# Storage of the norm-gain diagonals used to form the token-major normed rows in layer 1

A Trainium2 kernel in raw Bass, reviewed for correctness before it was run.

## The reference

~~~python
import jax
import jax.numpy as jnp
from jax import lax
import numpy as np
D_MODEL = 1024
BATCH = 1
SEQ = 256
DEPTH = 2
DEC_BATCH = 8
DEC_SEQ = 8
PAST_LEN = 2048
PAGE_SIZE = 128
N_META = 16
MIX_WIDTH = D_MODEL
POOL_WIDTH = MIX_WIDTH // 2
CONV_WIDTH = MIX_WIDTH - POOL_WIDTH
POOL_WINDOWS = (2, 4, 8, 16)
N_POOL_GROUPS = len(POOL_WINDOWS)
POOL_GROUP = POOL_WIDTH // N_POOL_GROUPS
POOL_BUF = max(POOL_WINDOWS) - 1
CONV_KERNEL = 31
CONV_BUF = CONV_KERNEL - 1
IN_COLS = POOL_WIDTH + 2 * CONV_WIDTH
D_FF = ((8 * D_MODEL // 3 + 255) // 256) * 256
N_EXPERTS = 8
TOP_K = 2
EXPERT_FF = 7 * D_MODEL // 2
N_DENSE = (DEPTH + 1) // 2
N_MOE = DEPTH // 2
RMS_EPS = 1e-6
LN_EPS = 1e-5
kernel_name = 'hybrid_pool_conformer_conv_decoder_step'
def _rmsnorm(x, g):
    xf = x.astype(jnp.float32)
    y = xf * lax.rsqrt(jnp.mean(xf * xf, axis=-1, keepdims=True) + RMS_EPS)
    return (y * g.astype(jnp.float32)).astype(x.dtype)
def _layernorm(x, g, b):
    xf = x.astype(jnp.float32)
    mu = jnp.mean(xf, axis=-1, keepdims=True)
    var = jnp.mean(jnp.square(xf - mu), axis=-1, keepdims=True)
    y = (xf - mu) * lax.rsqrt(var + LN_EPS)
    return (y * g.astype(jnp.float32) + b.astype(jnp.float32)).astype(x.dtype)
def _pool_mixer(u_past, u_new, start_pos, w_grp, scale):
    n_past = u_past.shape[1]
    ext = jnp.concatenate([u_past.astype(u_new.dtype), u_new], axis=1)
    length = ext.shape[1]
    cs = jnp.cumsum(ext.astype(jnp.float32), axis=1)
    cs0 = jnp.pad(cs, ((0, 0), (1, 0), (0, 0)))
    rows = jnp.arange(n_past, length)
    pos = start_pos + rows
    pooled = []
    for g, win in enumerate(POOL_WINDOWS):
        ch = slice(g * POOL_GROUP, (g + 1) * POOL_GROUP)
        lo = jnp.maximum(rows + 1 - win, 0)
        s = cs0[:, rows + 1, ch] - cs0[:, lo, ch]
        cnt = jnp.minimum(pos + 1, win).astype(jnp.float32)
        pooled.append(s / cnt[None, :, None])
    pooled = jnp.concatenate(pooled, axis=-1) - u_new.astype(jnp.float32)
    b, t, _ = u_new.shape
    pg = pooled.astype(u_new.dtype).reshape(b, t, N_POOL_GROUPS, POOL_GROUP)
    out = jnp.einsum('btgc,gcd->btgd', pg, w_grp).reshape(b, t, POOL_WIDTH) * scale
    return out, ext[:, length - POOL_BUF:]
def _conv_module(a_past, z, dw_w, dw_b, ln_g, ln_b, pw_w):
    v = z[..., :CONV_WIDTH] * jax.nn.sigmoid(z[..., CONV_WIDTH:])
    ext = jnp.concatenate([a_past.astype(v.dtype), v], axis=1)
    y = lax.conv_general_dilated(
        ext, dw_w[:, None, :].astype(v.dtype), window_strides=(1,), padding='VALID',
        dimension_numbers=('NWC', 'WIO', 'NWC'), feature_group_count=CONV_WIDTH) + dw_b
    y = jax.nn.silu(_layernorm(y, ln_g, ln_b))
    return y @ pw_w, ext[:, ext.shape[1] - CONV_BUF:]
def _swiglu(x, wg, wu, wd):
    return (jax.nn.silu(x @ wg) * (x @ wu)) @ wd
def _moe(x, router_w, wg, wu, wd):
    b, t, d = x.shape
    xf = x.reshape(b * t, d)
    logits = (xf @ router_w).astype(jnp.float32)
    top_val, top_idx = lax.top_k(logits, TOP_K)
    gates = jax.nn.softmax(top_val, axis=-1)
    combine = jnp.sum(jax.nn.one_hot(top_idx, N_EXPERTS, dtype=jnp.float32) * gates[..., None], axis=1)
    y = jnp.zeros((b * t, d), jnp.float32)
    for e in range(N_EXPERTS):
        y = y + combine[:, e:e + 1] * _swiglu(xf, wg[e], wu[e], wd[e]).astype(jnp.float32)
    return y.astype(x.dtype).reshape(b, t, d)
def _trunk(h, pool_pasts, conv_pasts, pool_start, norm1_g, w_in, pool_w, pool_scale, conv_dw_w, conv_dw_b,
           conv_ln_g, conv_ln_b, conv_pw_w, w_out, norm2_g, ffn_w_gate, ffn_w_up, ffn_w_down,
           router_w, moe_w_gate, moe_w_up, moe_w_down):
    new_pool, new_conv = [], []
    for l in range(DEPTH):
        hn = _rmsnorm(h, norm1_g[l])
        u = hn @ w_in[l]
        pool_out, pool_buf = _pool_mixer(pool_pasts[l], u[..., :POOL_WIDTH], pool_start, pool_w[l], pool_scale[l])
        conv_out, conv_buf = _conv_module(conv_pasts[l], u[..., POOL_WIDTH:], conv_dw_w[l], conv_dw_b[l],
                                          conv_ln_g[l], conv_ln_b[l], conv_pw_w[l])
        h = h + jnp.concatenate([pool_out, conv_out], axis=-1) @ w_out[l]
        hn = _rmsnorm(h, norm2_g[l])
        if l % 2 == 0:
            i = l // 2
            h = h + _swiglu(hn, ffn_w_gate[i], ffn_w_up[i], ffn_w_down[i])
        else:
            i = l // 2
            h = h + _moe(hn, router_w[i], moe_w_gate[i], moe_w_up[i], moe_w_down[i])
        new_pool.append(pool_buf)
        new_conv.append(conv_buf)
    return h, jnp.stack(new_pool), jnp.stack(new_conv)
def setup_inputs(seed: int = 0) -> dict:
    key = jax.random.key(seed)
    ks = jax.random.split(key, 24)
    f32 = jnp.float32
    def nrm(k, shape, scale):
        return jax.random.normal(k, shape, f32) * scale
    return {
        'x_prompt': nrm(ks[0], (BATCH, SEQ, D_MODEL), 1.0),
        'x_sample': nrm(ks[1], (DEC_BATCH, DEC_SEQ, D_MODEL), 1.0),
        'state_pool': nrm(ks[2], (DEPTH, DEC_BATCH, POOL_BUF, POOL_WIDTH), 1.0),
        'state_conv': nrm(ks[3], (DEPTH, DEC_BATCH, CONV_BUF, CONV_WIDTH), 0.5),
        'meta_tokens': nrm(ks[4], (N_META, D_MODEL), 1.0),
        'norm1_g': 1.0 + nrm(ks[5], (DEPTH, D_MODEL), 0.02),
        'w_in': nrm(ks[6], (DEPTH, D_MODEL, IN_COLS), D_MODEL ** -0.5),
        'pool_w': nrm(ks[7], (DEPTH, N_POOL_GROUPS, POOL_GROUP, POOL_GROUP), POOL_GROUP ** -0.5),
        'pool_scale': 1.0 + nrm(ks[8], (DEPTH, POOL_WIDTH), 0.02),
        'conv_dw_w': nrm(ks[9], (DEPTH, CONV_KERNEL, CONV_WIDTH), CONV_KERNEL ** -0.5),
        'conv_dw_b': nrm(ks[10], (DEPTH, CONV_WIDTH), 0.02),
        'conv_ln_g': 1.0 + nrm(ks[11], (DEPTH, CONV_WIDTH), 0.02),
        'conv_ln_b': nrm(ks[12], (DEPTH, CONV_WIDTH), 0.02),
        'conv_pw_w': nrm(ks[13], (DEPTH, CONV_WIDTH, CONV_WIDTH), CONV_WIDTH ** -0.5),
        'w_out': nrm(ks[14], (DEPTH, MIX_WIDTH, D_MODEL), MIX_WIDTH ** -0.5),
        'norm2_g': 1.0 + nrm(ks[15], (DEPTH, D_MODEL), 0.02),
        'ffn_w_gate': nrm(ks[16], (N_DENSE, D_MODEL, D_FF), D_MODEL ** -0.5),
        'ffn_w_up': nrm(ks[17], (N_DENSE, D_MODEL, D_FF), D_MODEL ** -0.5),
        'ffn_w_down': nrm(ks[18], (N_DENSE, D_FF, D_MODEL), D_FF ** -0.5),
        'router_w': nrm(ks[19], (N_MOE, D_MODEL, N_EXPERTS), D_MODEL ** -0.5),
        'moe_w_gate': nrm(ks[20], (N_MOE, N_EXPERTS, D_MODEL, EXPERT_FF), D_MODEL ** -0.5),
        'moe_w_up': nrm(ks[21], (N_MOE, N_EXPERTS, D_MODEL, EXPERT_FF), D_MODEL ** -0.5),
        'moe_w_down': nrm(ks[22], (N_MOE, N_EXPERTS, EXPERT_FF, D_MODEL), EXPERT_FF ** -0.5),
        'final_norm_g': 1.0 + nrm(ks[23], (D_MODEL,), 0.02),
    }
def reference(x_prompt, x_sample, state_pool, state_conv, meta_tokens, norm1_g, w_in, pool_w, pool_scale,
              conv_dw_w, conv_dw_b, conv_ln_g, conv_ln_b, conv_pw_w, w_out, norm2_g, ffn_w_gate, ffn_w_up,
              ffn_w_down, router_w, moe_w_gate, moe_w_up, moe_w_down, final_norm_g):
    weights = (norm1_g, w_in, pool_w, pool_scale, conv_dw_w, conv_dw_b, conv_ln_g, conv_ln_b, conv_pw_w,
               w_out, norm2_g, ffn_w_gate, ffn_w_up, ffn_w_down, router_w, moe_w_gate, moe_w_up, moe_w_down)
    b = x_prompt.shape[0]
    meta = jnp.broadcast_to(meta_tokens[None].astype(x_prompt.dtype), (b, N_META, D_MODEL))
    hp = jnp.concatenate([meta, x_prompt], axis=1)
    zp = jnp.zeros((DEPTH, b, 0, POOL_WIDTH), x_prompt.dtype)
    zc = jnp.zeros((DEPTH, b, CONV_BUF, CONV_WIDTH), x_prompt.dtype)
    hp, new_pool_p, new_conv_p = _trunk(hp, zp, zc, 0, *weights)
    y_prompt = _rmsnorm(hp[:, N_META:], final_norm_g)
    hs, new_pool_s, new_conv_s = _trunk(x_sample, state_pool, state_conv, PAST_LEN - POOL_BUF, *weights)
    y_sample = _rmsnorm(hs, final_norm_g)
    return (y_prompt, y_sample, new_pool_p, new_conv_p, new_pool_s, new_conv_s)
_drawn_inputs = setup_inputs
def setup_inputs(seed=0):
    import zlib
    import numpy as np
    out = dict(_drawn_inputs(seed))
    spreads = {}
    factors = {}
    for name, (base, spread) in spreads.items():
        noise = np.random.default_rng([zlib.crc32(name.encode()), seed]).standard_normal(out[name].shape)
        drawn = base * np.exp(spread * noise) if base else spread * noise
        out[name] = jnp.asarray(drawn.astype(out[name].dtype))
    for name, factor in factors.items():
        out[name] = (out[name] * factor).astype(out[name].dtype)
    return out
~~~

## The kernel before

This version failed with a data race:

~~~text
RaceCondition: Single-core race (core 0)
WRITE(act_s) without proper synchronization with prior op READ(pool_ext) which is Pool instruction #138, but this WRITE is only synchronized with Pool instructions through #133.
Prior Instruction I-1163 :  PL TensorCopy wait:S[pool_step]>=121 out=[dt.float32@z_set+672:[[1344, 128], [1, 120]]] in=[dt.float32@pool_ext_set+1237:[[1884, 128], [23, 8], [1, 15]]]  update:S[pool_step]++1
Current Instruction I-2237 : ACT Activation out=[dt.float32@act_s_set:[[512, 128], [1, 128]]] in=[dt.float32@ident_set:[[128, 128], [1, 128]], 0, dt.float32@params_set+28:[[312, 128], [1, 1]], 0] func=ActivationFunctionType.Copy  update:S[gain_done]++1
~~~

Parts that the change does not touch are left out, as marked.

~~~python
from contextlib import ExitStack
import concourse.bass as bass
from concourse import mybir
F32 = mybir.dt.float32
F32R = mybir.dt.float32r
I32 = mybir.dt.int32
U32 = mybir.dt.uint32
ALU = mybir.AluOpType
ACT = mybir.ActivationFunctionType
AX = mybir.AxisListType
ds = bass.ds
P = 128
MM_BANKS = 6
RAW = 6
SPLIT = 3
SLOT = 2048
RSQRT_SEED = float(0x5F1FFFF9)
def hybrid_trunk(nc, x_prompt, x_sample, state_pool, state_conv, meta_tokens, norm1_g, w_in, pool_w,
                 pool_scale, conv_dw_w, conv_dw_b, conv_ln_g, conv_ln_b, conv_pw_w, w_out, norm2_g,
                 ffn_w_gate, ffn_w_up, ffn_w_down, router_w, moe_w_gate, moe_w_up, moe_w_down,
                 final_norm_g, y_prompt, y_sample, pool_p, conv_p, pool_s, conv_s):
    D = x_prompt.shape[2]
    SEQ, META = x_prompt.shape[1], meta_tokens.shape[0]
    DB, DS = x_sample.shape[0], x_sample.shape[1]
    L = w_in.shape[0]
    PW = state_pool.shape[3]
    CW = state_conv.shape[3]
    PB, CB = state_pool.shape[2], state_conv.shape[2]
    TAPS = conv_dw_w.shape[1]
    FF = ffn_w_gate.shape[2]
    NE = router_w.shape[2]
    EF = moe_w_gate.shape[3]
    KD = D // P
    TP = META + SEQ
    T = TP + DB * DS
    TT = T // 3
    KC = CW // P
    NG = PW // P
    NFT = FF // P
    WINDOWS = [2 << g for g in range(NG)]
    assert (L, KD, KC, NG, T % 3) == (2, 8, 4, 4, 0) and TT <= P
    PSEG, CSEG = PB + TP, CB + TP
    PS1, CS1 = PB + DS, CB + DS
    PEXT, CEXT = PSEG + DB * PS1, CSEG + DB * CS1
    HB = DB // 2
    WIN_ORDER = [2, 4, 3, 5, 1, 0]
    POOL_ORDER = (2, 3, 0, 1)
    PE_TILES, DVE_TILE = (0, 2, 3), 1
    Y_ORDER = (1, 0, 2, 3)
    DIAG_TAPS = SLOT // P
    VAR_AT = (6, 5)
    WARM = (12, 10)
    WARM_ROUTE = 4
    ROWS_AT = 3
    PE_TAPS = (TAPS, TAPS, TAPS - 1)
    DIAG_PARTS = [[(0, DIAG_TAPS), (DIAG_TAPS, n)] for n in PE_TAPS]
    N_DIAG = 2 * len(PE_TILES)
    W_AT, D_AT = (0, 1, 2, 5, 6, 11), (3, 4, 7, 8, 9, 10)
    S_POOL_W, S_PW, S_OUT = 12, 13, 14
    ACT_DIAG = (0, 1, 5)
    MIX_SLOTS = 12 + N_DIAG
    DOWN_PARTS = [[6, 6, 5, 5], [6, 6, 5, 5], [8, 8, 6], [8, 8, 6]]
    FFN_BASE = MIX_SLOTS
    N_GU = 2 * (FF // 256)
    DOWN_BASE = FFN_BASE + N_GU
    MIX_BASE = [0, DOWN_BASE + sum(len(x) for x in DOWN_PARTS)]
    MOE_BASE = MIX_BASE[1] + MIX_SLOTS
    NJ = EF // 512
    ES = 6 * NJ
    assert ES % RAW == 0
    CHUNKS = NE + 6
# ... lines 72 to 79 left out
    HALF_DONE = (5, KD - 1)
    STATE_AFTER = 3
    GROUP = {}
# ... lines 83 to 106 left out
    N_GROUPS = len(GROUP)
    xg = nc.dram_tensor("xg", (CHUNKS * P, D), F32, kind="Internal").ap()
    obuf = nc.dram_tensor("obuf", ((CHUNKS + 1) * P, D), F32, kind="Internal").ap()
    last_row = nc.dram_tensor("last_row", (T,), F32, kind="Internal").ap()
    xg_chunks = xg.rearrange("(c p) d -> c p d", p=P)
    obuf_chunks = obuf.rearrange("(c p) d -> c p d", p=P)
    with ExitStack() as ctx:
        def sem(name):
            return ctx.enter_context(nc.semaphore(name))
        def sb(name, shape, dt=F32, at=ctx):
            return at.enter_context(nc.sbuf_tensor(name, shape, dt))
# ... lines 118 to 120 left out
        h = sb("h", [P, KD, T])
        ident = sb("ident", [P, P])
        ones = sb("ones", [P, P])
        before = sb("before", [P, P])
        iota_slot = sb("iota_slot", [P, P])
        iota_e = sb("iota_e", [P, NE])
        inv_cnt = sb("inv_cnt", [P, 16])
        state_io = sb("state_io", [DB * PB, 5, 512])
        params = sb("params", [P, 64 + L * KC * TAPS])
        rw = sb("rw", [P, KD, NE])
        rwg = sb("rwg", [P, KD, NE])
        nt = sb("nt", [P, 3, 4])
        NG1, NG2, PSC, DWB, LNG, LNB = (0, KD), (16, KD), (32, NG), (40, KC), (48, KC), (56, KC)
        def col(l, which, k):
            c = which[0] + l * which[1] + k
            return params[:, c:c + 1]
        def tap(l, c, j):
            at = 64 + (l * KC + c) * TAPS + j
            return params[:, at:at + 1]
        dense = ExitStack()
        tap_hi = sb("tap_hi", [P, L * KC * TAPS], F32R, dense)
        tap_lo = sb("tap_lo", [P, L * KC * TAPS], F32, dense)
        x_hi = sb("x_hi", [P, KD, T], F32R, dense)
        x_lo = sb("x_lo", [P, KD, T], F32R, dense)
        rstd = sb("rstd", [P, T], F32, dense)
        scratch = sb("scratch", [P, 4, T], F32, dense)
        nrm_a, nrm_t = scratch[:, 0, :], scratch[:, 1, :]
        sqs, sq = scratch[:, 2, :], scratch[:, 3, :]
        mixer = ExitStack()
        win_sum = sb("win_sum", [P, 2, PEXT], F32, mixer)
        y_pool = sb("y_pool", [P, NG, T], F32, mixer)
        m_hi = sb("m_hi", [P, KD, T], F32R, mixer)
        m_lo = sb("m_lo", [P, KD, T], F32R, mixer)
        pool_ext = sb("pool_ext", [P, NG, PEXT], F32, mixer)
        conv_ext = sb("conv_ext", [P, KC, CEXT], F32, mixer)
        y = sb("y", [P, KC, T], F32, mixer)
        z = sb("z", [P, 4, T], F32, mixer)
        mixer.close()
        spread_in = scratch[0:TT, 0, :]
        e_hi = m_hi[:, KC:, :].rearrange("p k t -> p (k t)")[:, 0:3 * CSEG].rearrange("p (c t) -> p c t", c=3)
        e_lo = m_lo[:, KC:, :].rearrange("p k t -> p (k t)")[:, 0:3 * CSEG].rearrange("p (c t) -> p c t", c=3)
        ffn = ExitStack()
        f_hi = sb("f_hi", [P, NFT, T], F32R, ffn)
        f_lo = sb("f_lo", [P, NFT, T], F32R, ffn)
        gs, us = scratch[:, 0:2, :], scratch[:, 2:4, :]
        ffn.close()
        first = ExitStack()
        x_tok = sb("x_tok", [TT, 3, D], F32, first)
        par_rows = sb("par_rows", [64, P], F32, first)
        dw_rows = sb("dw_rows", [TAPS, L, CW], F32, first)
        first.close()
        dense.close()
        moe = ctx
        gb = sb("gb", [TT, 2, D], F32, moe)
        yt = sb("yt", [TT, 3, D], F32, moe)
        hn = sb("hn", [TT, 3, D], F32, moe)
        og = sb("og", [TT, 2, 3, D], F32, moe)
        hs = og[:, 1]
        xg_hi = sb("xg_hi", [P, KD, P], F32R, moe)
        xg_lo = sb("xg_lo", [P, KD, P], F32R, moe)
        act_s = sb("act_s", [P, 512], F32, moe)
        act_f = sb("act_f", [P, 512], F32, moe)
        ft_hi = sb("ft_hi", [P, 2, 4, P], F32R, moe)
        ft_lo = sb("ft_lo", [P, 2, 4, P], F32R, moe)
        h_flat = h[:].rearrange("p k t -> p (k t)")
        o, xs = h_flat[:, 0:D], h_flat[:, D:2 * D]
        earlier_e = sb("earlier_e", [P, NE, NE], F32, moe)
        extra_base = sb("extra_base", [P, NE], F32, moe)
        pos0 = sb("pos0", [TT, 3], F32, moe)
        sel = sb("sel", [TT, 3, P], F32, moe)
        top = sb("top", [TT, 3, 8], F32, moe)
        top_i = sb("top_i", [TT, 3, 8], U32, moe)
        top_f = sb("top_f", [TT, 3, 2], F32, moe)
        gt = sb("gt", [TT, 3, 4], F32, moe)
        hot2 = sb("hot2", [TT, 3, 2, NE], F32, moe)
        hot = sb("hot", [TT, 4, NE], F32, moe)
# ... lines 197 to 227 left out
        ps = ctx.enter_context(nc.psum_tensor("ps", [P, 8, 512], F32))
        SUM_BANK, TOKEN_SUMS = ps[:, 6, 0:T], ps[0:TT, 7, 0:3]
        TAP_BANK, N_TAPS = ps[:, 6, 0:L * KC * TAPS], L * KC * TAPS
        SQUARE_SUMS = ps[0:TT, 7, 4 * NE:4 * NE + 3]
        G_, U_, T_, X0, X1 = (ps[:, i, :] for i in (0, 1, 2, 5, 6))
        D_ = ps[:, 3:5, :]
        CONV_SUM = ps[:, 7, P:P + TP]
        LAST_BANKS = [ps[:, i, :] for i in (0, 1, 2, 5, 6, 7)]
# ... lines 236 to 293 left out
        PIECES = token_pieces()
        SRC = {"meta": meta_tokens, "prompt": x_prompt[0], "sample": x_sample.rearrange("a b d -> (a b) d")}
        DST = {"prompt": y_prompt[0], "sample": y_sample.rearrange("a b d -> (a b) d")}
# ... lines 297 to 303 left out
        SUMS = {name: i for i, name in enumerate(
# ... lines 305 to 330 left out
        SLOTS = dense_slots()
# ... lines 332 to 343 left out
        M_ORDER = (*POOL_ORDER[:2], *range(NG, KD), *POOL_ORDER[2:])
        DIAG = {MIX_BASE[l] + D_AT[k]: (l, k) for l in range(L) for k in range(N_DIAG)}
# ... lines 346 to 373 left out
        DENSE_USED, W_BASE = dense_used()
        PASS_USED = [None] * ES
# ... lines 376 to 379 left out
        W_PASS = PASS_USED.count(None)
        N_W = 0
# ... lines 382 to 393 left out
        def split_hi_dense(act, n):
            r, hi, lo = parts(n, slot_size(n))
            if is_diag(n):
# ... lines 397 to 404 left out
                for j in range(taps):
                    at = (l * KC + c) * TAPS + a + j
                    if k in ACT_DIAG:
                        nc.scalar.activation(hi[:, j * P:(j + 1) * P], ident[:], ACT.Copy,
                                             scale=tap_hi[:, at:at + 1].bitcast(F32)).then_inc(diag_hi_act, 1)
                    nc.scalar.activation(lo[:, j * P:(j + 1) * P], ident[:], ACT.Copy, scale=tap_lo[:, at:at + 1]
                                         ).then_inc(diag_lo_done, 1)
                return
            act.wait_ge(landed[n % RAW], loads(n))
            if n >= SPLIT:
                wait_used_dense(act, n - SPLIT)
            nc.scalar.activation(hi, r, ACT.Copy).then_inc(hi_done, 1)
        def split_lo_dense(dve, n):
            r, hi, lo = parts(n, slot_size(n))
# ... lines 419 to 433 left out
        def split_hi_pass(act, p, i):
# ... lines 435 to 437 left out
            wait_used_pass(act, p, i - SPLIT)
            nc.scalar.activation(hi, r, ACT.Copy).then_inc(hi_done, 1)
        def split_lo_pass(dve, p, i):
            r, hi, lo = parts(MOE_BASE + i)
# ... lines 442 to 519 left out
        def _(pool):
# ... lines 521 to 699 left out
            link(nc.gpsimd.iota(slot_id[:], pattern=[[0, 1]], base=0, channel_multiplier=1,
                                allow_small_or_imprecise_dtypes=True))
            pool.wait_ge(last_sent, 16)
            pool.dma_start(last_bc, last_row.rearrange("(a t) -> a t", a=1).broadcast_to([P, T])).then_inc(last_landed, 16)
# ... lines 704 to 716 left out
        FU = FF // 256
        LOOPS = FU // 3
# ... lines 719 to 721 left out
        def split_hi_gu(act, i, s):
            r, hi, _ = parts(FFN_BASE + s)
            act.wait_ge(landed[(FFN_BASE + s) % RAW], i * 16 + loads(FFN_BASE + s))
            act.wait_ge(mm_done, i * 12 + (GU0 + 2 * (s - SPLIT + 1)))
            nc.scalar.activation(hi, r, ACT.Copy).then_inc(hi_done, 1)
        def split_lo_gu(dve, i, s):
            r, hi, lo = parts(FFN_BASE + s)
# ... lines 729 to 731 left out
        def _(act):
            split_to, split_at = splitter(act, split_hi_dense)
            step = [0]
            for (at, n), w in ((NG1, norm1_g), (NG2, norm2_g), (PSC, pool_scale), (DWB, conv_dw_b),
                               (LNG, conv_ln_g), (LNB, conv_ln_b)):
                act.dma_start(par_rows[at:at + L * n, :], w.rearrange("l (k p) -> (l k) p", p=P)
                              ).then_inc(par_landed, 16)
            act.dma_start(dw_rows[:], conv_dw_w.rearrange("l t c -> t l c")).then_inc(taps_landed, 16)
            def x_hi_parts(i, l, which, ks=range(KD)):
                for k in ks:
                    if k == 0:
                        act.wait_ge(evac, max(h_group(i, 0), GROUP[("params",)] + 1))
                    act.wait_ge(evac, h_group(i, k))
                    nc.scalar.activation(x_hi[:, k, :], h[:, k, :], ACT.Copy, scale=col(l, which, k)
                                         ).then_inc(x_hi_done, 1)
            def mixer_layer(l):
                b = MIX_BASE[l]
                if l == 0:
# ... lines 750 to 755 left out
                    act.wait_ge(taps_read, 1)
                    nc.scalar.activation(tap_hi[:], params[:, 64:], ACT.Copy).then_inc(tap_hi_done, 1)
                split_to(b + W_AT[2])
                split_to(b + D_AT[0])
                def past_rows():
                    act.wait_ge(evac, GROUP[("past_pool", l)])
                    act.wait_ge(mm_done, GROUP[("past_pool", l)] + 1)
                    nc.scalar.activation(
                        pool_ext[:, :, PSEG:PEXT].rearrange("p g (b t) -> p g b t", b=DB)[:, :, :, 0:PB],
                        ps[:, GROUP[("past_pool", l)] % MM_BANKS, 0:NG * DB * PB].rearrange(
                            "p (g b t) -> p g b t", g=NG, b=DB), ACT.Copy).then_inc(evac, 1)
                    for i in (0, 1):
                        act.wait_ge(mm_done, GROUP[("past_conv", l, i)] + 1)
                        nc.scalar.activation(
                            conv_ext[:, 2 * i:2 * i + 2, CSEG:CEXT].rearrange("p g (b t) -> p g b t", b=DB)[:, :, :, 0:CB],
                            ps[:, GROUP[("past_conv", l, i)] % MM_BANKS, 0:2 * DB * CB].rearrange(
                                "p (g b t) -> p g b t", g=2, b=DB), ACT.Copy).then_inc(evac, 1)
                def conv_with_bias(c):
                    act.wait_ge(evac, GROUP[("conv", l, c)])
                    act.wait_ge(mm_done, GROUP[("conv", l, c)] + 1)
                    nc.scalar.activation(y[:, c, 0:TP], ps[:, GROUP[("conv", l, c)] % MM_BANKS, 0:TP], ACT.Identity,
                                         bias=col(l, DWB, c)).then_inc(y_prompt_ready, 1)
                    act.wait_ge(y_prompt_ready, 2 * l + PE_TILES.index(c) + 1)
                    act.sem_inc(evac, 1)
                def gated(half):
                    for i in (0, 1):
                        c = 2 * half + i
                        act.wait_ge(z_scaled, KC * l + c + 1)
                        nc.scalar.activation(z[:, 2 + i, :], z[:, 2 + i, :], ACT.Tanh, scale=0.5
                                             ).then_inc(tanh_done, 1)
                    act.wait_ge(ext_zero, l + 1)
                    for q, c in enumerate(PE_TILES):
                        if c // 2 == half:
                            act.wait_ge(v_done, 8 * l + 2 * c + 1)
                            nc.scalar.activation(e_hi[:, q, :], conv_ext[:, c, 0:CSEG], ACT.Copy
                                                 ).then_inc(e_hi_done, 1)
                past_rows()
# ... lines 793 to 797 left out
                def pooled_high(g):
                    q = POOL_ORDER.index(g)
                    act.wait_ge(pooled, NG * l + q + 1)
                    nc.scalar.activation(pooled_at(g)[0], y_pool[:, g, :], ACT.Copy).then_inc(pooled_hi, 1)
                def m_high(name, k, scale):
                    act.wait_ge(mm_done, GROUP[name] + 1)
                    nc.scalar.activation(m_hi[:, k, :], ps[:, GROUP[name] % MM_BANKS, 0:T], ACT.Copy, scale=scale
                                         ).then_inc(m_hi_done, 1)
                split_to(b + D_AT[5])
                conv_with_bias(PE_TILES[1])
                pooled_high(POOL_ORDER[0])
                pooled_high(POOL_ORDER[1])
                split_to(b + S_PW)
                for c in range(KC):
                    act.wait_ge(ln_centred, KC * l + c + 1)
                    nc.scalar.activation(z[:, c, :], y[:, c, :], ACT.Square).then_inc(ln_sq, 1)
                for c in range(KC):
                    act.wait_ge(ln_scaled, KC * l + c + 1)
                    step[0] += 1
                    nc.scalar.activation(z[:, c, :], y[:, c, :], ACT.Silu, scale=col(l, LNG, c), bias=col(l, LNB, c)
                                         ).then_inc(act_step, 1)
                    act.wait_ge(act_step, step[0])
                    if c == 0:
                        act.wait_ge(mm_done, GROUP[("win", l, 2 * WIN_ORDER[-1] + 1)] + 1)
                    nc.scalar.activation(x_hi[:, c, :], z[:, c, :], ACT.Copy).then_inc(ln_act, 1)
                for g in POOL_ORDER[:2]:
                    m_high(("pool", l, g), g, col(l, PSC, g))
                split_to(b + S_OUT)
                pooled_high(POOL_ORDER[2])
                for m in range(KC):
                    if m == KC - 1:
                        pooled_high(POOL_ORDER[3])
                    m_high(("pw", l, m), NG + m, 1.0)
                for g in POOL_ORDER[2:]:
                    m_high(("pool", l, g), g, col(l, PSC, g))
                for s in range(4):
                    split_to(b + S_OUT + 2 + s)
                    if l == 0:
                        x_hi_parts(1, 0, NG2, (2 * s, 2 * s + 1))
                        continue
                    if s == 0:
                        for k in range(4):
                            nc.scalar.activation(act_s[:, P * k:P * (k + 1)], ident[:], ACT.Copy, scale=col(1, NG2, 4 + k)
                                                 ).then_inc(gain_done, 1)
                    for k in (2 * s, 2 * s + 1):
                        act.wait_ge(evac, GROUP[("wout", 1, k)] + 1)
                        nc.scalar.activation(squared(k), h[:, k, :], ACT.Square).then_inc(h_sq, 1)
            half = SLOT // 2
            act.wait_ge(half_landed, 16)
            nc.scalar.activation(w_hi[:, 0, 0:half], raw[:, 0, 0:half], ACT.Copy).then_inc(half_hi_done, 1)
            for k in range(KD // 2, KD):
                act.wait_ge(evac, GROUP[("x", k)])
                act.wait_ge(mm_done, GROUP[("x", k)] + 1)
                nc.scalar.activation(h[:, k, :], ps[:, GROUP[("x", k)] % MM_BANKS, 0:T], ACT.Copy).then_inc(evac, 1)
            x_hi_parts(0, 0, NG1, range(KD // 2))
            act.wait_ge(landed[0], 16)
            nc.scalar.activation(w_hi[:, 0, half:SLOT], raw[:, 0, half:SLOT], ACT.Copy).then_inc(hi_done, 1)
            split_at[0] = 1
            x_hi_parts(0, 0, NG1, range(KD // 2, KD))
            mixer_layer(0)
            def gate_up(i, uu, split):
                u = i * 3 + uu
                split(2 * uu + 2)
                for x in (0, 1):
                    act.wait_ge(gate_scaled, u * 2 + (x + 1))
                    nc.scalar.activation(gs[:, x, :], gs[:, x, :], ACT.Silu).then_inc(silu_done, 1)
                split(2 * uu + 3)
                for x in (0, 1):
                    act.wait_ge(f_ready, u * 2 + (x + 1))
                    nc.scalar.activation(f_hi[:, ds(u * 2 + x, 1), :], us[:, x:x + 1, :], ACT.Copy
                                         ).then_inc(f_hi_done, 1)
            with act.Fori(0, LOOPS) as i:
                for uu in range(3):
                    gate_up(i, uu, lambda s, i=i: split_hi_gu(act, i, s))
            split_at[0] = FFN_BASE + 6 * LOOPS + 2
            for uu in range(FU - 3 * LOOPS):
                gate_up(LOOPS, uu, lambda s: split_to(FFN_BASE + 6 * LOOPS + s))
            n = DOWN_BASE
            for c, ks in enumerate(DOWN_PARTS):
# ... lines 877 to 888 left out
            for t in range(3):
                act.wait_ge(mm_done, GROUP[("hn", t)] + 1)
                nc.scalar.activation(hn[:, t, 512:1024], ps[0:TT, GROUP[("hn", t)] % MM_BANKS, :], ACT.Copy
                                     ).then_inc(hn_turned, 1)
                act.wait_ge(hn_turned, t + 1)
                act.sem_inc(evac, 1)
            for t in range(3):
                act.wait_ge(mm_done, GROUP[("htok", t, 1)] + 1)
                nc.scalar.activation(yt[:, t, 512:1024], ps[0:TT, GROUP[("htok", t, 1)] % MM_BANKS, :], ACT.Copy
                                     ).then_inc(evac, 1)
            nc.scalar.activation(table_load[:, 1:2], ones[0:1, 0:1], ACT.Exp)
            act.wait_ge(gap_done, 1)
            nc.scalar.activation(gt[:, :, 1], gt[:, :, 0], ACT.Exp).then_inc(exp_done, 1)
            def gathered_hi(p, i):
                act.wait_ge(gather_done, p * 2 + (i + 1))
                nc.scalar.activation(xg_hi[:, 4 * i:4 * i + 4, :], (X0, X1)[i].rearrange("p (k s) -> p k s", k=4), ACT.Copy
                                     ).then_inc(xg_hi_done, 1)
            def out_copy(p):
                act.wait_ge(d_done, p + 1)
                act.wait_ge(o_stored, p * 16 + 16)
                for i in (0, 1):
                    nc.scalar.activation(o[:, 512 * i:512 * (i + 1)], D_[:, i, :], ACT.Copy).then_inc(o_done, 1)
            def expert_pass(p, rows_at=None):
                def after(i):
                    for j in range(NJ):
                        c = p * NJ + j
                        if i == gate_slot(j) + 1:
                            act.wait_ge(g_done, c + 1)
                            act.wait_ge(e_f, c + 1)
                            nc.scalar.activation(act_s[:], G_, ACT.Silu).then_inc(e_silu, 1)
                        if i == turn_slot(j):
                            act.wait_ge(t_done, c + 2)
                            nc.scalar.activation(ft_hi[:, j % 2], T_.rearrange("p (k s) -> p k s", k=4), ACT.Copy
                                                 ).then_inc(ft_hi_done, 1)
                    if i == 0:
                        out_copy(p)
                nc.scalar.activation(table_load[:, 0:1], ones[0:1, 0:1], ACT.Silu)
                for i in range(ES):
# ... lines 927 to 931 left out
                    if i == rows_at:
                        act.wait_ge(hn_done, 3)
                        for t in range(3):
                            nc.scalar.activation(hs[:, t, :], hn[:, t, :], ACT.Copy, scale=nt[0:TT, t, 1:2]
                                                 ).then_inc(hn_scaled, 1)
            expert_pass(0, ROWS_AT)
# ... lines 938 to 947 left out
            for i in (0, 1):
                nc.scalar.activation(o_hi[:, 512 * i:512 * (i + 1)], D_[:, i, :], ACT.Copy).then_inc(o_hi_done, 1)
            token_squares(hn, [(t, i) for i in (0, 1) for t in range(3)],
                          lambda t, i: act.wait_ge(y_added, 6 + 3 * i + t + 1), fin_sq)
        @block.vector
        def _(dve):
# ... lines 954 to 978 left out
            def rstd_by_token(name, n, eps):
# ... lines 980 to 987 left out
                nc.vector.tensor_tensor(spread_in.rearrange("p (t n) -> p t n", t=3),
                                        ident[0:TT, 0:TT].unsqueeze(1).broadcast_to([TT, 3, TT]),
                                        nt[0:TT, :, 1:2].broadcast_to([TT, 3, TT]), ALU.mult
                                        ).then_inc(factors_done, 1)
            def x_lo_parts(i, l, which, ks=range(KD)):
                for k in ks:
                    dve.wait_ge(x_hi_done, KD * i + k + 1)
                    nc.vector.scalar_tensor_tensor(x_lo[:, k, :], h[:, k, :], col(l, which, k),
                                                   x_hi[:, k, :].bitcast(F32), ALU.mult, ALU.subtract
                                                   ).then_inc(x_lo_done, 1)
# ... lines 998 to 1018 left out
            def mixer_layer(l):
                b = MIX_BASE[l]
                def conv_prompt(c, taps):
                    src, dst = conv_ext[:, c], y[:, c, 0:TP]
                    for j in taps:
                        if c == PE_TILES[-1]:
                            link(nc.vector.tensor_scalar(dst, src[:, j:j + TP], tap(l, c, j), col(l, DWB, c),
                                                         ALU.mult, ALU.add))
                        elif j == 0:
                            link(nc.vector.tensor_scalar(CONV_SUM, src[:, j:j + TP], tap(l, c, j), col(l, DWB, c),
                                                         ALU.mult, ALU.add))
                        else:
# ... lines 1031 to 1122 left out
                def pooled_low(g):
                    hi, lo = pooled_at(g)
                    dve.wait_ge(pooled_hi, NG * l + POOL_ORDER.index(g) + 1)
                    nc.vector.tensor_tensor(lo, y_pool[:, g, :], hi.bitcast(F32), ALU.subtract).then_inc(pooled_lo, 1)
                def m_low(name, k, scale=None):
                    dve.wait_ge(m_hi_done, KD * l + M_ORDER.index(k) + 1)
                    src, hi = bank(name)[:, 0:T], m_hi[:, k, :].bitcast(F32)
# ... lines 1130 to 1174 left out
                for s in range(4):
# ... lines 1176 to 1195 left out
                    if l == 0 and s == 1:
                        dve.wait_ge(rw_landed, 16)
                        for k in range(KD):
                            nc.vector.tensor_scalar(rwg[:, k, :], rw[:, k, :], col(1, NG2, k), None, ALU.mult).then_inc(rwg_done, 1)
                if l == 0:
                    copy_states(0)
# ... lines 1202 to 1295 left out
            def hidden(c):
                dve.wait_ge(u_done, c + 1)
                dve.wait_ge(e_silu, c + 2)
                dve.wait_ge(t_done, c + 1)
                nc.vector.tensor_tensor(act_f[:], act_s[:], U_, ALU.mult).then_inc(e_f, 1)
            def expert_pass(p):
                def after(i):
# ... lines 1303 to 1353 left out
        def _(pe):
# ... lines 1355 to 1385 left out
            def spread(name, n):
                pe.wait_ge(sums_read, SUMS[name])
                pe.wait_ge(factors_done, n)
                nc.tensor.matmul(SUM_BANK, ones[0:TT, :], spread_in, start=True, stop=True).then_inc(sums_done, 1)
            def keep_busy(n, bank=7):
                for _ in range(n):
# ... lines 1392 to 1396 left out
            for k in range(KD):
                if k == KD // 2:
                    pe.wait_ge(par_landed, 16 * 6)
                    out = group(("params",))
                    nc.tensor.transpose(out[:, 0:64], par_rows[:], ident[0:64, 0:64]).then_inc(mm_done, 1)
                out = group(("x", k))
                for t in range(3):
                    ins = nc.tensor.transpose(out[:, TT * t:TT * (t + 1)], x_tok[:, t, P * k:P * (k + 1)], ident[0:TT, 0:TT])
                ins.then_inc(mm_done, 1)
            keep_busy(WARM[1])
# ... lines 1407 to 1421 left out
            def ranks():
                pe.wait_ge(hot_done, 2)
                flat = hot[:].rearrange("p t e -> p (t e)")
                nc.tensor.matmul(ps[:, 7, 0:4 * NE], before[0:TT, :], flat, start=True, stop=False)
                for t in range(3):
                    ins = nc.tensor.matmul(ps[:, 7, NE * (t + 1):4 * NE].rearrange("p (u e) -> p u e", e=NE), ones[0:TT, :],
                                           hot[:, t, :].unsqueeze(1).broadcast_to([TT, 3 - t, NE]), start=False, stop=t == 2)
                ins.then_inc(ranks_done, 1)
            def turn_states(l):
# ... lines 1431 to 1436 left out
                for i, (_, rows) in enumerate(state_dsts(l)):
                    out = group(("state", l, i))
                    for g in range(NG):
                        ins = nc.tensor.transpose(out[0:rows, P * g:P * (g + 1)], srcs[i](g), ident[:])
                    ins.then_inc(mm_done, 1)
            def mixer_layer(l):
# ... lines 1443 to 1449 left out
                if l == 0:
# ... lines 1451 to 1466 left out
                    for o in range(L * KC):
                        ins = nc.tensor.transpose(TAP_BANK[:, TAPS * o:TAPS * (o + 1)],
                                                  dw_rows[:, o // KC, P * (o % KC):P * (o % KC + 1)],
                                                  ident[0:TAPS, 0:TAPS])
                    ins.then_inc(taps_turned, 1)
                else:
# ... lines 1473 to 1481 left out
                for g in range(NG):
                    ins = nc.tensor.transpose(out[:, n_rows * g:n_rows * (g + 1)], state_io[:, 0, P * g:P * (g + 1)],
                                              ident[0:n_rows, 0:n_rows])
                ins.then_inc(mm_done, 1)
                for i in (0, 1):
                    out = group(("past_conv", l, i))
                    for c in (0, 1):
                        for hb in (0, 1):
                            at = n_rows * (2 * c + hb)
                            ins = nc.tensor.transpose(out[:, at:at + n_rows],
                                                      state_io[:, 1 + hb, P * (2 * i + c):P * (2 * i + c + 1)],
                                                      ident[0:n_rows, 0:n_rows])
                    ins.then_inc(mm_done, 1)
                w_in_slot(2)
# ... lines 1496 to 1524 left out
                def pool_map(g):
# ... lines 1526 to 1528 left out
                    x = pooled_at(g)
                    mm3(out[:, 0:T], hi[:, g, :], lo[:, g, :], x[0], x[1], True, True).then_inc(mm_done, 1)
                pe.wait_ge(sums_read, SUMS[("mean", l)])
                for c in Y_ORDER:
# ... lines 1533 to 1564 left out
                        ins = nc.tensor.matmul(ps[0:TT, 6, NE * t:NE * (t + 1)], h[:, k, TT * t:TT * (t + 1)],
                                               rwg[:, k, :], start=(k == 0 and t == 0), stop=(k == KD - 1 and t == 2))
                    return ins
                def token_squares(k):
                    pe.wait_ge(h_sq, k + 1)
                    for t in range(3):
                        ins = nc.tensor.matmul(SQUARE_SUMS[:, t:t + 1], squared(k)[:, TT * t:TT * (t + 1)],
                                               ones[:, 0:1], start=(k == 0 and t == 0), stop=(k == KD - 1 and t == 2))
                    return ins
                for s in range(4):
                    split_ready(b + S_OUT + s)
                    hi, lo = dense_slot(b + S_OUT + s, 256)
                    for i in (0, 1):
                        out = group(("wout", l, 2 * s + i))
                        for k in M_ORDER:
                            if s == 0 and i == 0:
                                pe.wait_ge(evac, GROUP[("pool", l, k) if k < NG else ("pw", l, k - NG)] + 1)
                            cols = slice(P * i, P * (i + 1))
                            ins = mm3(out[:, 0:T], hi[:, k, cols], lo[:, k, cols], m_hi[:, k, :], m_lo[:, k, :],
                                      k == M_ORDER[0], k == M_ORDER[-1])
                        ins.then_inc(mm_done, 1)
                        if l == 1 and s and i == (0 if s == 3 else 1):
                            for k in (2 * s - 2, 2 * s - 1):
                                logits(k)
                                token_squares(k)
                    m = 2 * s + 1
                    if l == 1 and m == KD - 1:
                        logits(KD - 2)
                        logits(KD - 1).then_inc(logits_done, 1)
                        token_squares(KD - 2)
                        token_squares(KD - 1).then_inc(squares_done, 1)
                        pe.wait_ge(gain_done, 4)
                        for t in range(3):
                            out = group(("hn", t))
                            for k in range(4):
                                ins = nc.tensor.matmul(out[0:TT, P * k:P * (k + 1)], h[:, 4 + k, TT * t:TT * (t + 1)],
                                                       act_s[:, P * k:P * (k + 1)], start=True, stop=True)
                            ins.then_inc(mm_done, 1)
                        ranks()
                    if l == 1 and m == STATE_AFTER:
                        turn_states(1)
                    if l == 1 and m in HALF_DONE:
                        i = HALF_DONE.index(m)
                        for t in range(3):
                            out = group(("htok", t, i))
                            for k in range(4):
                                ins = nc.tensor.transpose(out[0:TT, P * k:P * (k + 1)],
                                                          h[:, 4 * i + k, TT * t:TT * (t + 1)], ident[:])
                            ins.then_inc(mm_done, 1)
                if l == 0:
                    turn_states(0)
            mixer_layer(0)
            sums(("norm", 1), [sqs], sq_ready, lambda c: 1)
            pe.wait_ge(x_lo_done, KD * 2)
            def gate_up(i, uu):
                u = i * 3 + uu
                for s in (0, 1):
                    pe.wait_ge(lo_done, u * 2 + (FFN_BASE + s + 1))
                    hi, lo = dense_slot(FFN_BASE + 2 * uu + s, 256)
                    for x in (0, 1):
                        pe.wait_ge(evac, u * 4 + (GU0 + 2 * s + x - MM_BANKS + 1))
                        for k in range(KD):
                            cols = slice(P * x, P * (x + 1))
                            ins = mm3(gu_bank(uu, 2 * s + x), hi[:, k, cols], lo[:, k, cols], x_hi[:, k, :], x_lo[:, k, :],
                                      k == 0, k == KD - 1)
                        ins.then_inc(mm_done, 1)
            with pe.Fori(0, LOOPS) as i:
                for uu in range(3):
                    gate_up(i, uu)
            for uu in range(FU - 3 * LOOPS):
                gate_up(LOOPS, uu)
            n = DOWN_BASE
            for c, ks in enumerate(DOWN_PARTS):
# ... lines 1638 to 1666 left out
            def gather(p, half):
                for m in range(4 * half, 4 * half + 4):
                    ins = nc.tensor.transpose((X0, X1)[half][:, P * (m % 4):P * (m % 4 + 1)], xs[:, P * m:P * (m + 1)],
                                              ident[:])
                ins.then_inc(gather_done, 1)
            def expert_pass(p):
                def turn(j):
                    pe.wait_ge(e_f, p * NJ + (j + 2))
                    pe.wait_ge(ft_lo_done, p * NJ + (j + 1))
                    for k in range(4):
                        ins = nc.tensor.transpose(T_[:, P * k:P * (k + 1)], act_f[:, P * k:P * (k + 1)], ident[:])
                    ins.then_inc(t_done, 1)
                def hidden(j, slot0, out, done):
# ... lines 1680 to 1730 left out
            for i in (0, 1):
                pe.wait_ge(o_lo_done, i + 1)
                for t in range(3):
                    out = LAST_BANKS[3 * i + t][0:TT, :]
                    cols = slice(512 * i, 512 * (i + 1))
                    nc.tensor.matmul(out, sel_t[:, TT * t:TT * (t + 1)], o_hi[:, cols], start=True, stop=False)
                    nc.tensor.matmul(out, sel_t[:, TT * t:TT * (t + 1)], o_lo[:, cols], start=False, stop=True
                                     ).then_inc(last_done, 1)
_INS = ['x_prompt', 'x_sample', 'state_pool', 'state_conv', 'meta_tokens', 'norm1_g', 'w_in', 'pool_w', 'pool_scale',
        'conv_dw_w', 'conv_dw_b', 'conv_ln_g', 'conv_ln_b', 'conv_pw_w', 'w_out', 'norm2_g', 'ffn_w_gate', 'ffn_w_up',
        'ffn_w_down', 'router_w', 'moe_w_gate', 'moe_w_up', 'moe_w_down', 'final_norm_g']
def kernel(**inputs):
# ... lines 1743 to 1748 left out
    for name in _INS:
        a = _np.ascontiguousarray(inputs[name])
        arrays[f"in_{name}_dram"] = a
        args.append(nc.dram_tensor(f"in_{name}_dram", a.shape, _mybir.dt.from_np(a.dtype), kind="ExternalInput").ap())
# ... lines 1753 to 1757 left out
    for i, shape in enumerate(outs):
        args.append(nc.dram_tensor(f"out_{i}_dram", tuple(shape), _mybir.dt.float32, kind="ExternalOutput").ap())
# ... lines 1760 to 1763 left out
~~~

## The change

The second half of the layer-1 normed rows is formed on TensorE by multiplying `h` with diagonal matrices that hold the second norm's gain. The four diagonals used to live in `act_s`, whose bytes belong to `pool_ext` during the mixer. They now live in `gain_diag`, a flat view of `win_sum`, which the pool mixer has finished with when ScalarE builds them. The writer and reader keep the `gain_done` handshake.

~~~diff
--- before.py
+++ after.py
@@ -156,8 +156,9 @@
         y = sb("y", [P, KC, T], F32, mixer)
         z = sb("z", [P, 4, T], F32, mixer)
         mixer.close()
         spread_in = scratch[0:TT, 0, :]
+        gain_diag = win_sum[:].rearrange("p s t -> p (s t)")
         e_hi = m_hi[:, KC:, :].rearrange("p k t -> p (k t)")[:, 0:3 * CSEG].rearrange("p (c t) -> p c t", c=3)
         e_lo = m_lo[:, KC:, :].rearrange("p k t -> p (k t)")[:, 0:3 * CSEG].rearrange("p (c t) -> p c t", c=3)
         ffn = ExitStack()
         f_hi = sb("f_hi", [P, NFT, T], F32R, ffn)
@@ -836,9 +837,9 @@
                         x_hi_parts(1, 0, NG2, (2 * s, 2 * s + 1))
                         continue
                     if s == 0:
                         for k in range(4):
-                            nc.scalar.activation(act_s[:, P * k:P * (k + 1)], ident[:], ACT.Copy, scale=col(1, NG2, 4 + k)
+                            nc.scalar.activation(gain_diag[:, P * k:P * (k + 1)], ident[:], ACT.Copy, scale=col(1, NG2, 4 + k)
                                                  ).then_inc(gain_done, 1)
                     for k in (2 * s, 2 * s + 1):
                         act.wait_ge(evac, GROUP[("wout", 1, k)] + 1)
                         nc.scalar.activation(squared(k), h[:, k, :], ACT.Square).then_inc(h_sq, 1)
@@ -1597,9 +1598,9 @@
                         for t in range(3):
                             out = group(("hn", t))
                             for k in range(4):
                                 ins = nc.tensor.matmul(out[0:TT, P * k:P * (k + 1)], h[:, 4 + k, TT * t:TT * (t + 1)],
-                                                       act_s[:, P * k:P * (k + 1)], start=True, stop=True)
+                                                       gain_diag[:, P * k:P * (k + 1)], start=True, stop=True)
                             ins.then_inc(mm_done, 1)
                         ranks()
                     if l == 1 and m == STATE_AFTER:
                         turn_states(1)
~~~

## The check

The check is the build for the chip, then a run in the instruction-level simulator with its race detector on. The run must end, and the outputs must be finite and agree with the reference within bounds. The ways it can end:

A. it passes
B. a data race: two accesses to the same memory (SBUF, PSUM or DRAM) that nothing orders, a PSUM bank conflict among them
C. a semaphore race: a wait that different increments can meet, or an increment or clear that is not ordered with a wait and can change what the wait sees
D. deadlock or hang: instructions wait on each other for ever, whether the build finds the cycle, the simulator stops, or the run times out
E. NaN or inf turns up in an output or on the way
F. wrong values: finite, but they differ from the reference by more than the check allows
G. a read of memory that was never written or still holds another tile's data, or an access out of bounds
H. the build refuses the kernel: no space, an operand or instruction that the hardware rules do not allow, or a check of the builder such as low-precision accumulation
I. the chip stops the program with an error

## The review, before the run

**Old fault.** Sizes in fp32 words per partition, counted from the start of `dense`, with T = 336, PEXT = 471 and CEXT = 606:
- `tap_hi` and `tap_lo` take 0..496, `x_hi` ends at 3184, `x_lo` at 5872, `rstd` at 6208 and `scratch` at 7552.
- `win_sum` is 7552..8494, `y_pool` ends at 9840, `m_hi` at 12528 and `m_lo` at 15216. `pool_ext` is 15216..17100.

The `moe` tensors start again at 0:
- `gb` is 0..2048, `yt` 2048..5120, `hn` 5120..8192, `og` 8192..14336, `xg_hi` and `xg_lo` end at 16384, and `act_s` is 16384..16896.

This map reproduces the reported race. The Pool read begins at 15216 + 1237 = 16453, inside the first 128 columns of `act_s`. The change removes that overlap.

**win_sum against its old users.** ScalarE runs `pooled_high(POOL_ORDER[3])` before the diagonals, which waits for `pooled` >= 8, the last pooled group of layer 1. The report says ScalarE was already ordered after Pool #133. If the window sums run only on Pool and `pooled` marks each group's last read, `win_sum` is dead. No later mixer layer uses it. Likely safe.

**gain_diag against the moe tensors.** The four diagonals take 7552..8064. `hn[:, 2, :]` is 7168..8192, so `gain_diag` lies on `hn[:, 2, 384:896]`.

- Second half of `hn`: ScalarE writes `hn[:, t, 512:1024]` after `act.wait_ge(mm_done, GROUP[("hn", t)] + 1)`. Only t = 2 touches the diagonals, and TensorE has read them all by then. Safe.
- First half of `hn`: `hn[:, 2, 0:512]` is 7168..7680. It covers `gain_diag[:, 0:128]`, the diagonal for k = 0, on 112 partitions. The writer is in omitted code and signals through `hn_done`, which ScalarE waits on with value 3, apparently one count per token tile.

The source of that first half is `("htok", t, 0)`, turned at `m == 5`. The diagonals are read at `m == KD - 1`, two output columns later. The natural writer is Pool, multiplying `yt` by `gb` once the first half is evacuated.

One visible guard on the read is `pe.wait_ge(gain_done, 4)`. It orders ScalarE's write before the read and says nothing about a writer of `hn`. `hot_done` is waited on only afterwards, in `ranks()`.

An early Pool write therefore lands on the k = 0 diagonal with nothing ordering it against the matmul. If VectorE writes it in its evacuation stream before `wout` 6 and 7, the later `evac` waits would order the write. The matmul would then multiply by `hn` values, giving finite wrong results. It is safe only if the first half waits for something after the `hn` matmuls, such as `("htok", t, 1)`. This place deserves the least trust.

**ScalarE write against the `hn` writer.** The diagonals are issued before the `h_sq` squares. TensorE waits on `h_sq` before the `m == 5` transposes, so that write-write pair is probably ordered. The read is the exposed side.

**Counts.** `gain_done` gets 4 increments, only for l = 1 and s = 0, and the wait is 4. ScalarE adds no wait, so the change creates no new cycle.

**Shapes and dtypes.** `win_sum[:]` flattens to 942 columns and 512 are used. It is fp32, like `act_s`. Each output is 112 x 128, and four fill one bank.

**PSUM.** Each of the four matmuls has `start=True` on disjoint columns and none accumulates. The Trainium skill's PSUM page says such a start clears written-bits over the bank but not data, so the packing holds.

**Uninitialised reads.** All 512 columns are written on 128 partitions before `gain_done` reaches 4.

**Other aliases.** `f_hi` covers 7552 onward, but its use ends before layer 1. `og` begins at 8192 and misses the diagonals. The placement of `squared(k)` is omitted and could not be closed.

Chances: A 0.20, B 0.60, C 0.02, D 0.03, E 0.01, F 0.11, G 0.01, H 0.02, I 0.00.

Forecast: B

## The result

The version read memory that it had not written, or went out of bounds.

~~~text
RuntimeError: Attempt to read data for sbuf tensor win_sum (id: 27) accessed memory that's potentially conflicting with
  - hn (line 117, 
~~~

## The repair

A later version passed the same check. Against the failing version:

~~~diff
--- before.py
+++ after.py
@@ -151,19 +151,18 @@
         y_pool = sb("y_pool", [P, NG, T], F32, mixer)
         m_hi = sb("m_hi", [P, KD, T], F32R, mixer)
         m_lo = sb("m_lo", [P, KD, T], F32R, mixer)
         pool_ext = sb("pool_ext", [P, NG, PEXT], F32, mixer)
         conv_ext = sb("conv_ext", [P, KC, CEXT], F32, mixer)
         y = sb("y", [P, KC, T], F32, mixer)
         z = sb("z", [P, 4, T], F32, mixer)
         mixer.close()
         spread_in = scratch[0:TT, 0, :]
-        gain_diag = win_sum[:].rearrange("p s t -> p (s t)")
         e_hi = m_hi[:, KC:, :].rearrange("p k t -> p (k t)")[:, 0:3 * CSEG].rearrange("p (c t) -> p c t", c=3)
         e_lo = m_lo[:, KC:, :].rearrange("p k t -> p (k t)")[:, 0:3 * CSEG].rearrange("p (c t) -> p c t", c=3)
         ffn = ExitStack()
         f_hi = sb("f_hi", [P, NFT, T], F32R, ffn)
         f_lo = sb("f_lo", [P, NFT, T], F32R, ffn)
         gs, us = scratch[:, 0:2, :], scratch[:, 2:4, :]
         ffn.close()
         first = ExitStack()
         x_tok = sb("x_tok", [TT, 3, D], F32, first)
@@ -831,20 +830,21 @@
                     m_high(("pw", l, m), NG + m, 1.0)
                 for g in POOL_ORDER[2:]:
                     m_high(("pool", l, g), g, col(l, PSC, g))
                 for s in range(4):
                     split_to(b + S_OUT + 2 + s)
                     if l == 0:
                         x_hi_parts(1, 0, NG2, (2 * s, 2 * s + 1))
                         continue
                     if s == 0:
+                        act.wait_ge(evac, GROUP[("wout", 1, 0)] + 1)
                         for k in range(4):
-                            nc.scalar.activation(gain_diag[:, P * k:P * (k + 1)], ident[:], ACT.Copy, scale=col(1, NG2, 4 + k)
+                            nc.scalar.activation(z[:, k, P:2 * P], ident[:], ACT.Copy, scale=col(1, NG2, 4 + k)
                                                  ).then_inc(gain_done, 1)
                     for k in (2 * s, 2 * s + 1):
                         act.wait_ge(evac, GROUP[("wout", 1, k)] + 1)
                         nc.scalar.activation(squared(k), h[:, k, :], ACT.Square).then_inc(h_sq, 1)
             half = SLOT // 2
             act.wait_ge(half_landed, 16)
             nc.scalar.activation(w_hi[:, 0, 0:half], raw[:, 0, 0:half], ACT.Copy).then_inc(half_hi_done, 1)
             for k in range(KD // 2, KD):
                 act.wait_ge(evac, GROUP[("x", k)])
@@ -1593,19 +1593,19 @@
                         logits(KD - 2)
                         logits(KD - 1).then_inc(logits_done, 1)
                         token_squares(KD - 2)
                         token_squares(KD - 1).then_inc(squares_done, 1)
                         pe.wait_ge(gain_done, 4)
                         for t in range(3):
                             out = group(("hn", t))
                             for k in range(4):
                                 ins = nc.tensor.matmul(out[0:TT, P * k:P * (k + 1)], h[:, 4 + k, TT * t:TT * (t + 1)],
-                                                       gain_diag[:, P * k:P * (k + 1)], start=True, stop=True)
+                                                       z[:, k, P:2 * P], start=True, stop=True)
                             ins.then_inc(mm_done, 1)
                         ranks()
                     if l == 1 and m == STATE_AFTER:
                         turn_states(1)
                     if l == 1 and m in HALF_DONE:
                         i = HALF_DONE.index(m)
                         for t in range(3):
                             out = group(("htok", t, i))
                             for k in range(4):
~~~

## Which parts matter

Each of these was run through the same check:

- only the part of the repair at lines 840 to 841 (from `for k in range(4):`) of the failing version: read memory that it had not written, or went out of bounds, as before
- only the part of the repair at lines 1602 to 1602 (from `gain_diag[:, P * k:P * (k + 1)], start=True, stop=True)`) of the failing version: gave wrong values ("output 0 (1, 256, 1024): relative error 1.314e+00 (under 2e-2 is asked for); farthest at (0, 105, 155): 3.459649085998535 for -3.0764360427856445 / output 1 (8, 8, 1024): relative error 1.317e+00 (under 2e-2 is asked for); farthest at (2, 6, 786): -2.6513407230377197 for 3.4948556423187256 / output 2 (2, 1, 15, 512): relative error 6.385e-07 (under 2e-2 is asked for); farthest at (1, 0, 5, 222): -1.057107925415039 for -1.0571041107177734")
- the repair without its part at lines 160 to 160 (from `gain_diag = win_sum[:].rearrange("p s t -> p (s t)")`) of the failing version: passed the check

## Why

**The fault.** `gain_diag = win_sum[:].rearrange("p s t -> p (s t)")` puts the four gain diagonals on bytes that `hn` also owns. Both `mixer.close()` and `dense.close()` come before `hn` is declared, so the allocator gives the same addresses out again.

The arithmetic is in fp32 words per partition from the start of `dense`.
- `tap_hi`, `tap_lo`, `x_hi`, `x_lo`, `rstd` and `scratch` end at 7552, so the 512 columns of `gain_diag` used are 7552..8064.
- `gb` and `yt` end at 5120, so `hn` is 5120..8192 and `hn[:, 2, :]` is 7168..8192.
- The diagonals therefore lie on `hn[:, 2, 384:896]`. The one for k = 0, at 7552..7680, is on the last 128 columns of the first half, `hn[:, 2, 0:512]`.

**The order of events.** ScalarE writes the diagonals in layer 1 at `s == 0`, early in the output projection. TensorE reads them only at `m == KD - 1`, after the projection's last group. In between, the `m == 5` step turns the first half of `h` into token rows (`("htok", t, 0)`), from which the first half of `hn` can be formed.

ScalarE's own write of `hn[:, t, 512:1024]` waits for `mm_done` of `("hn", t)`. Only t = 2 touches the diagonals, and by then they have been read. That leaves a write of the first half, in lines not printed, as the likely one to take the bytes before the read. The message fits: `sbuf tensor win_sum` is read and the conflicting tensor is `hn`. `pe.wait_ge(gain_done, 4)` shows only that the diagonals were written, not that they are still there.

**What the runs decide.** With only the reader changed, to `z[:, k, P:2 * P]`, the refusal goes away and outputs 0 and 1 are wrong. The refused access is therefore the matmul's read of `gain_diag`. The values are wrong there because the diagonals were still written to `gain_diag`, so `z` did not hold them. That run reached the comparison, so ScalarE's write to those bytes was not itself stopped.

With only the writer changed, the matmul still reads `win_sum` bytes now under `hn`, and the refusal stays. Without the deletion of the `gain_diag` line the repair passes, so that line only names a view.

**The repair.** Writer and reader move together to `z[:, k, P:2 * P]`. `z` starts at 20872 on the same map, far past the end of `hn`. This cures the fault, because the diagonals now survive until they are read. Columns 128..256 also miss the columns 0..120 of `z[:, 2]` that the Pool copy in the earlier race report fills (`z_set+672`).

The added `act.wait_ge(evac, GROUP[("wout", 1, 0)] + 1)` places the write after the first `wout` evacuation, by which time the normed rows built from `z` should have been consumed. It was run only together with the new write, so whether it is needed is not settled.

**Not settled.** The engine and line that write the first half of `hn`, and whether any semaphore orders that write against the matmul, are not shown. The message is cut off after `hn (line 117, `, and 117 is the shared allocation line in `sb`.

## On a chip

It would very likely do harm: the k = 0 diagonal would be partly overwritten with `hn` values on up to 112 partitions, and the matmuls would give wrong normed rows with no error raised. This rests on the address map from the code and on the order seen in the simulator; nothing shown ran on a chip.

## The review in hindsight

The review found the place. It computed that `gain_diag` lies on `hn[:, 2, 384:896]`, saw that the first half covers the k = 0 diagonal, and named this as deserving the least trust. It then chose another letter, B.

The step that went wrong is "The matmul would then multiply by `hn` values, giving finite wrong results." The simulator refuses a matmul's read of bytes that another tensor has taken since. A write of `hn` that comes first, even an ordered one, is therefore caught at the read, before any values are compared; whether an unordered one would have been reported as a race instead is not shown.

The uninitialised-read check made the same slip. "All 512 columns are written on 128 partitions before `gain_done` reaches 4" answers only whether the bytes were ever written. It does not ask whose they are at the read, and G got 0.01.

"The natural writer is Pool" was a guess. The printed code did show that the turn at `m == 5` precedes the diagonals' read at `m == KD - 1`, so an overwrite before the read was the case to weigh by the letter it would produce. The writer itself is in lines left out.

## What to carry to other kernels

When scratch data moves into a buffer whose last use has passed, compute its address range against every tensor allocated after the scope closed, and follow that range until the last read of the scratch. A semaphore for the producer does not show that the data is still there. In this simulator, a matmul's read through the old tensor after a newer tensor has taken the bytes is refused at the read. Move writer and reader together: here either half alone failed.
